# A change to a kernel

A Trainium2 kernel in Tile. Each change is traced through the code before it is run; then its result is given, and at the end why.

## The inputs

From the reference program:

~~~python
D_MODEL = 1024
BATCH = 1
SEQ = 256
DEPTH = 1
N_META = 16
BLOCK = 128
LEAD_PAD = BLOCK - N_META
SB_HEAD_DIM = 64
SB_WIDTH = D_MODEL // 2
SB_HEADS = SB_WIDTH // SB_HEAD_DIM
HG_HEAD_DIM = 128
HG_WIDTH = D_MODEL - SB_WIDTH
HG_HEADS = HG_WIDTH // HG_HEAD_DIM
MIX_WIDTH = SB_WIDTH + HG_WIDTH
IN_SPLITS = [SB_WIDTH, SB_WIDTH, SB_WIDTH, HG_WIDTH, HG_WIDTH, HG_WIDTH, HG_WIDTH]
IN_PROJ_WIDTH = sum(IN_SPLITS)
N_GROUPS = 4
EXPERTS_PER_GROUP = 8
N_EXPERTS = N_GROUPS * EXPERTS_PER_GROUP
TOP_K_IN_GROUP = 2
EXPERT_FF = D_MODEL // 2
MOE_BLOCK = 128
EPS = 1e-6
DEPTH_2 = 2
N_MEM = 256
HEAD_DIM = 64
MAIN_W = 3 * D_MODEL // 4
N_HEADS = MAIN_W // HEAD_DIM
MEM_HEADS = 4
MEM_W = D_MODEL - MAIN_W
MEM_HEAD_DIM = MEM_W // MEM_HEADS
MIX_W = MAIN_W + MEM_W
NSA_KV_HEADS = 1
NSA_KV_W = NSA_KV_HEADS * HEAD_DIM
CMP_LEN = 32
CMP_STRIDE = 16
CMP_HIDDEN = 4 * HEAD_DIM
SLC_BLOCK = 64
SLC_TOPK = 16
WINDOW = 512
NSA_Q_CHUNK = 64
FORCE_SCORE = 1.0e4
MOBA_BLOCK = 256
def setup_inputs(seed=0):
    out = dict(first_inputs(seed))
    for name, value in second_inputs(seed + 1).items():
        if name != "x":
            out[name + "_2"] = value
    return out
def setup_inputs(seed=0):
    import zlib
    import numpy as np
    out = dict(_drawn_inputs(seed))
    spreads = {}
    factors = {'hg_gain': 3.282,
     'g_ffn': 2.777,
     'b_router_group': 7.214,
     'b_router_expert': 6.059,
     'g_final': 2.701,
     'a_cmp_pe_k_2': 8.0,
     'a_cmp_w1_k_2': 3.085,
     'a_cmp_w2_k_2': 3.262,
     'a_cmp_pe_v_2': 6.098,
     'a_w_mem_kv_2': 2.828,
     'b_w_mem_kv_2': 2.88,
     'ffn_conv_b_2': 8.0}
    for name, (base, spread) in spreads.items():
        noise = np.random.default_rng([zlib.crc32(name.encode()), seed]).standard_normal(out[name].shape)
        drawn = base * np.exp(spread * noise) if base else spread * noise
        out[name] = jnp.asarray(drawn.astype(out[name].dtype))
    for name, factor in factors.items():
        out[name] = (out[name] * factor).astype(out[name].dtype)
    return out
~~~

## The kernel

This version passes the check below. Parts that the changes do not touch are left out, as marked.

~~~python
from contextlib import ExitStack
import numpy as np
import concourse.bass as bass
import concourse.tile as tile
from concourse import mybir
F32 = mybir.dt.float32
F32R = mybir.dt.float32r
I32 = mybir.dt.int32
U32 = mybir.dt.uint32
AF = mybir.ActivationFunctionType
ALU = mybir.AluOpType
AX = mybir.AxisListType
PSUM = bass.MemoryType.PSUM
DRAM = bass.MemoryType.DRAM
D = 1024
PA, PB = 24, 6
EPS = 1e-6
LEVELS = (64, 32, 16, 8, 4, 2, 1)
W_OUT = (0, 1, 4, 5, 6, 7, 2, 3)
def shape_consts():
    p = np.arange(128)[:, None] % 64
    j = np.arange(64)[None, :]
    lev = []
    for L in LEVELS[1:]:
        lev.append((p // (2 * L) == j // (2 * L)) & (p % (2 * L) < L) & (j % (2 * L) >= L))
    lev.append(p == j)
    return np.concatenate(lev, axis=1).astype(np.float32)
class Ctx:
    pass
def make(tc, I, out, tap):
    K = Ctx()
    nc = K.nc = tc.nc
    K.tc, K.I, K.out, K.tap = tc, I, out, tap
    def mm(o, a, b, start, stop):
        return nc.tensor.matmul(o, a, b, start=start, stop=stop, skip_group_check=True)
    def bank():
        return K.psp.tile([128, 512], F32, name="ps", tag="ps")
    def wtile():
        return K.ring.tile([128, 4096], F32, name="wt", tag="wt")
    def rpow(dst, src, scale, eps, on=nc.gpsimd):
        n = dst.shape[-1]
        on.tensor_scalar(out=dst, in0=src, scalar1=scale, scalar2=eps, op0=ALU.mult, op1=ALU.add)
        return nc.gpsimd.tensor_tensor(out=dst, in0=dst, in1=K.mhalf[:, 0:n], op=ALU.pow).ins
    def split(src, dims, dst=None, on=nc.vector):
        wh, wl = dst or (K.wsp.tile([128, 1024], F32R, name=n, tag=n) for n in ("wh", "wl"))
        n = 1
        for d in dims:
            n *= d
        wh, wl = [t[:, 0:n].rearrange("p (a b) -> p a b", a=dims[0]) for t in (wh, wl)]
        with ExitStack() as es:
            if K.nbehind:
                K.nbehind -= 1
                for i in K.behind:
                    es.enter_context(tc.issue_after(i))
            nc.scalar.copy(wh, src)
            on.tensor_tensor(out=wl, in0=src, in1=wh.bitcast(F32), op=ALU.subtract)
        return wh, wl
    def pulse(n):
        ps = bank()
        for _ in range(n):
            mm(ps[:, 0:128], K.ident, K.ident, True, True)
    K.nbehind = 0
    K.pulse = pulse
    K.mm, K.bank, K.wtile, K.rpow, K.split = mm, bank, wtile, rpow, split
    return K
def mixer(K):
    nc, tc, I, tap, mm, bank, rpow, split = K.nc, K.tc, K.I, K.tap, K.mm, K.bank, K.rpow, K.split
    ident, epsr, h = K.ident, K.epsr, K.h
    V = nc.vector
    p1 = ExitStack()
    a0 = p1.enter_context(tc.tile_pool(name="a0", bufs=1))
    p2 = ExitStack()
    a1 = p2.enter_context(tc.tile_pool(name="a1", bufs=1))
    early = ExitStack()
    e1 = early.enter_context(tc.tile_pool(name="e1", bufs=1))
# ... lines 76 to 84 stand in the diff
    prm = e1.tile([24, 128], F32, name="prm")
    rb = a1.tile([33, NH], F32, name="rb")
    oh = e1.tile([33, 384], F32, name="oh")
    V.memset(rb, 1e30)
    w_in = I["w_in"][0].rearrange("(k p) f -> p k f", p=128)
    w_out = I["w_out"][0].rearrange("(k p) f -> p k f", p=128)
    quarters = [w_in[:, :, 512 * s + 128 * c:512 * s + 128 * c + 128] if s not in (2, 5) else
                w_in[:, 2 * c:2 * c + 2, 512 * s:512 * s + 512] for s in (4, 3, 6, 0, 1, 2, 5) for c in range(4)]
    quarters += [w_out[:, k:k + 1] for k in W_OUT]
    qtile = K.wtile()
    views, loads = [], []
    def refill():
        n = len(views)
        if n < len(quarters):
            q = quarters[n]
            v = qtile[:, 1024 * (n % 4):1024 * (n % 4) + 1024].rearrange("p (a b) -> p a b", a=q.shape[1])
            loads.append(nc.sync.dma_start(v, q))
            views.append(v)
    def small(dst, src):
        nc.sync.dma_start(dst, src.rearrange("o (c p) -> (o c) p", p=128))
    refill()
    refill()
    small(prm[0:8], I["lb_logits"])
    refill()
    small(prm[8:12], I["sb_gain"])
    small(prm[12:16], I["hg_gain"])
    small(prm[16:24], I["g_ffn"])
    refill()
    nc.sync.dma_start(rb[0:32], I["rel_bias_2"])
    nc.sync.dma_start(oh, I["c_rel"])
    negtri = a1.tile([128, 128], F32, name="negtri")
    nc.gpsimd.memset(negtri, -1.0)
    nc.gpsimd.affine_select(out=negtri, in_=negtri, pattern=[[-1, 128]], compare_op=ALU.is_ge,
                            fill=0.0, base=0, channel_multiplier=1)
    negone = a1.tile([128, 128], F32, name="negone")
    V.memset(negone, -1.0)
    bd64 = a1.tile([128, 128], F32, name="bd64")
    V.memset(bd64, 0.0)
    V.memset(bd64[0:64, 0:64], 1.0 / 64)
    V.memset(bd64[64:128, 64:128], 1.0 / 64)
    o128 = a1.tile([128, 128], F32, name="o128")
    V.memset(o128, 1.0 / 128)
    ones = a1.tile([128, 128], F32, name="ones")
    V.memset(ones, 1.0)
    metri = a1.tile([128, 128], F32, name="metri")
    V.memset(metri, 0.0)
    am = a1.tile([128, 8, 32], F32, name="am")
    V.memset(am, 0.0)
    def weights():
        for n in range(28):
            v = views[n]
            yield split(v, v.shape[1:], on=nc.gpsimd if n == 0 else V), v
            if n < 20:
                refill()
            if n in (18, 21, 24):
                with tc.issue_after(loads[-1].ins):
                    K.fetch(n // 3 - 5)
        yield None
    stream = weights()
    pend = []
    def parts():
        pend.append(next(stream))
        return pend.pop(0)
    an = e1.tile([128, 2, D], F32, name="an")
    mq = e1.tile([16, D], F32, name="mq")
    ssq, rstd = ([a1.tile([128, 1], F32, name=f"{n}{t}") for t in range(3)] for n in ("ssq", "rstd"))
    V.memset(ssq[2], 1.0)
    gmix = a1.tile([128, 8], F32, name="gmix")
    par = a1.tile([128, 24], F32, name="par")
    sbg = par[:, 8:12]
    hgg = par[:, 12:16]
    ah = a0.tile([128, 8, 272], F32R, name="ah")
    al = a0.tile([128, 8, 272], F32R, name="al")
    ohr = a1.tile([33, 384], F32R, name="ohr")
    def factor(t):
        return rpow(rstd[t], ssq[t], 1.0 / D, EPS, V)
    def scale(t):
        V.tensor_scalar(out=an[:, t], in0=h[:, t], scalar1=rstd[t], scalar2=None, op0=ALU.mult)
    with tc.manual_schedule():
        K.pulse(PA)
# ... lines 165 to 178 stand in the diff
        pend.append(next(stream))
        pss = [bank() for _ in range(8)]
        for t in range(2):
            for k in range(8):
                ks = slice(128 * k, 128 * k + 128)
# ... lines 184 to 193 stand in the diff
                                    in_=negone[32 * j:32 * j + 32, 0:32], pattern=[[-1, 32]],
                                    compare_op=ALU.is_ge, fill=0.0, base=0, channel_multiplier=1)
            nc.gpsimd.affine_select(out=metri[32 * j:32 * j + 32, 32 * j:32 * j + 32],
                                    in_=metri[32 * j:32 * j + 32, 32 * j:32 * j + 32], pattern=[[0, 32]],
                                    compare_op=ALU.is_ge, fill=0.0, base=15, channel_multiplier=-1)
    am_ = nc.gpsimd.tensor_tensor(out=am[:, :, 0:16], in0=ah[:, :, 0:16].bitcast(F32), in1=al[:, :, 0:16].bitcast(F32),
                                  op=ALU.add)
    pp = bank()
    nc.tensor.transpose(pp[:, 0:24], prm, ident[0:24, 0:24])
    V.tensor_copy(par, pp[:, 0:24])
    V.tensor_copy(ohr, oh)
    early.close()
    with tc.issue_after(getattr(am_, "ins", am_)):
        early_loads(K, par[:, 16:24])
    mixh, mixl = ah[:, :, 16:272], al[:, :, 16:272]
    a2 = p2.enter_context(tc.tile_pool(name="a2", bufs=2))
    p3, p4 = ExitStack(), ExitStack()
    a3 = p3.enter_context(tc.tile_pool(name="a3", bufs=1, side="right"))
    a4 = p4.enter_context(tc.tile_pool(name="a4", bufs=1))
    lbx = a1.tile([128, 4], F32, name="lbx")
    lb = a1.tile([128, 4], F32, name="lb")
    omlb = a1.tile([128, 4], F32, name="omlb")
    V.tensor_tensor(out=lbx, in0=par[:, 0:4], in1=par[:, 4:8], op=ALU.subtract)
    nc.scalar.activation(lb, lbx, AF.Sigmoid)
    V.tensor_scalar(out=omlb, in0=lb, scalar1=-1.0, scalar2=1.0, op0=ALU.mult, op1=ALU.add)
    work = [[] for _ in range(11)] + [[lambda: biases(K, a1, rb, ohr)]]
    def fill():
        if work:
            for f in work.pop(0):
                f()
    def proj_T(c0, evac):
        n = 272 - c0
        for c in range(4):
            (wh, wl), _ = parts()
            po = bank()
            for k in range(8):
                mm(po[:, 0:n], wh[:, k], ah[:, k, c0:], k == 0, False)
                mm(po[:, 0:n], wh[:, k], al[:, k, c0:], False, False)
            for k in range(8):
                mm(po[:, 0:n], wl[:, k], ah[:, k, c0:], False, k == 7)
            evac(c, po[:, 0:n])
            fill()
    def proj_N(dst, dstm):
        V.memset(dstm, 0.0)
        po = [bank() for _ in range(2)]
        pm = bank()
        for kp in range(4):
            (wh, wl), wt = parts()
            for kk in range(2):
                k = 2 * kp + kk
                for t in range(2):
                    ts = slice(16 + 128 * t, 144 + 128 * t)
                    mm(po[t], ah[:, k, ts], wh[:, kk], k == 0, False)
                    mm(po[t], al[:, k, ts], wh[:, kk], False, False)
                    mm(po[t], ah[:, k, ts], wl[:, kk], False, k == 7)
                for j in range(4):
                    mm(pm[32 * j:32 * j + 32, 0:128], am[:, k], wt[:, kk, 128 * j:128 * j + 128], k == 0, k == 7)
            refill()
            if kp < 3:
                fill()
        for t in range(2):
            nc.scalar.copy(dst[:, t], po[t])
        for j in range(4):
            V.tensor_copy(dstm[32 * j:32 * j + 32, j], pm[32 * j:32 * j + 32, 0:128])
        fill()
    hk = a3.tile([128, 4, 256], F32, name="hk")
    hkm = a3.tile([128, 4, 16], F32, name="hkm")
    lf = a4.tile([128, 4, 272], F32, name="lf", tag="lf")
    bc = a3.tile([128, 4, 256], F32, name="bc", tag="bc")
    bcm = a3.tile([128, 4, 16], F32, name="bcm")
    hq = a3.tile([128, 4, 256], F32, name="hq")
    sg = a4.tile([128, 4, 256], F32, name="sg", tag="sg")
    def evac_f(c, po):
        s1 = a3.tile([128, 272], F32, name="s1", tag="kq", bufs=2)
        nc.scalar.activation(lf[:, c], po, AF.Sigmoid)
        nc.scalar.activation(s1, po, AF.Sigmoid, scale=-1.0)
        V.tensor_scalar(out=hkm[:, c], in0=s1[:, 0:16], scalar1=omlb[:, c:c + 1], scalar2=None, op0=ALU.mult)
        V.tensor_scalar(out=hk[:, c], in0=s1[:, 16:272], scalar1=omlb[:, c:c + 1], scalar2=None, op0=ALU.mult)
    last = []
    def evac_silu(dst):
        def f(c, po):
            last.append(nc.scalar.activation(dst[:, c], po, AF.Sigmoid))
            V.tensor_tensor(out=dst[:, c], in0=dst[:, c], in1=po, op=ALU.mult)
        return f
    proj_T(0, evac_f)
    proj_T(16, evac_silu(hq))
# ... lines 280 to 285 stand in the diff
    behind.enter_context(tc.issue_after(getattr(tab, "ins", tab)))
    hv = a4.tile([128, 2, 512], F32, name="hv", tag="hv")
    hvm = a4.tile([128, 4, 128], F32, name="hvm")
    kmA = a3.tile([128, 4, 32], F32, name="kmA")
    kmB = a3.tile([128, 4, 32], F32, name="kmB")
    SM = a4.tile([128, 256], F32, name="SM")
    SX = a4.tile([128, 4, 128], F32, name="SX")
    CS = a4.tile([128, 8, 64], F32, name="CS")
    st = {}
    def hg_scan():
        for c in range(4):
            nc.scalar.activation(lf[:, c], lf[:, c], AF.Ln, scale=omlb[:, c:c + 1], bias=lb[:, c:c + 1])
            for (dst, o, n) in ((bcm[:, c], 0, 16), (bc[:, c, 0:128], 16, 128), (bc[:, c, 128:256], 144, 128)):
                V.tensor_tensor_scan(out=dst, data0=ones[:, 0:n], data1=lf[:, c, o:o + n], initial=0.0,
                                     op0=ALU.mult, op1=ALU.add)
    def hg_inter():
        dec = a3.tile([128, 4], F32, name="dec")
        V.memset(kmA, 0.0)
        V.memset(kmB, 0.0)
        em = a3.tile([128, 4, 16], F32, name="em")
        V.tensor_tensor(out=em, in0=bcm[:, :, 15:16].to_broadcast([128, 4, 16]), in1=bcm, op=ALU.subtract)
        nc.scalar.activation(em, em, AF.Exp)
        V.tensor_tensor(out=kmA[:, :, 0:16], in0=hkm, in1=em, op=ALU.mult)
        nc.scalar.activation(dec.unsqueeze(2), bc[:, :, 127:128], AF.Exp)
        V.tensor_tensor(out=kmB[:, :, 0:16], in0=kmA[:, :, 0:16], in1=dec.unsqueeze(2).to_broadcast([128, 4, 16]),
                        op=ALU.mult)
        qi = st["qi"] = a3.tile([128, 4, 256], F32, name="qi", tag="kq", bufs=2)
        nc.scalar.activation(qi, bc, AF.Exp)
        V.tensor_tensor(out=qi, in0=qi, in1=hq, op=ALU.mult)
        kx = st["kx"] = a2.tile([128, 4, 128], F32, name="kx", tag="spe")
        V.tensor_tensor(out=kx, in0=bc[:, :, 127:128].to_broadcast([128, 4, 128]), in1=bc[:, :, 0:128], op=ALU.subtract)
        nc.scalar.activation(kx, kx, AF.Exp)
        V.tensor_tensor(out=kx, in0=kx, in1=hk[:, :, 0:128], op=ALU.mult)
    def hg_inter_mm():
        qi, kx = st["qi"], st["kx"]
        pm = bank()
        for hd in range(4):
            ms = slice(32 * hd, 32 * hd + 32)
            mm(pm[ms, 0:128], kmA[:, hd], qi[:, hd, 0:128], True, False)
            mm(pm[ms, 128:256], kmB[:, hd], qi[:, hd, 128:256], False, True)
        nc.scalar.copy(SM, pm[:, 0:256])
        px = bank()
        for hd in range(4):
            mm(px[:, 128 * hd:128 * hd + 128], kx[:, hd], qi[:, hd, 128:256], True, True)
        nc.scalar.copy(SX, px.rearrange("p (a b) -> p a b", a=4))
    def lev_prep(li):
        def f():
            L = LEVELS[li]
            nb = 1024 // (2 * L)
            kq = st[li] = a3.tile([128, 4, 256], F32, name="kq", tag="kq", bufs=2)
            v = kq.rearrange("p a (b i) -> p (a b) i", i=2 * L)
            b = bc.rearrange("p a (b i) -> p (a b) i", i=2 * L)
            hk3 = hk.rearrange("p a (b i) -> p (a b) i", i=2 * L)
            hq3 = hq.rearrange("p a (b i) -> p (a b) i", i=2 * L)
            V.tensor_tensor(out=v, in0=b, in1=b[:, :, L - 1:L].to_broadcast([128, nb, 2 * L]), op=ALU.subtract)
            nc.scalar.activation(v[:, :, 0:L], v[:, :, 0:L], AF.Exp, scale=-1.0)
            nc.scalar.activation(v[:, :, L:2 * L], v[:, :, L:2 * L], AF.Exp)
            V.tensor_tensor(out=v[:, :, 0:L], in0=v[:, :, 0:L], in1=hk3[:, :, 0:L], op=ALU.mult)
            V.tensor_tensor(out=v[:, :, L:2 * L], in0=v[:, :, L:2 * L], in1=hq3[:, :, L:2 * L], op=ALU.mult)
        return f
    def lev_mm(li):
        def f():
            ka, qa = (st[li], st[li]) if li < 7 else (hk, hq)
            ps = bank()
            for g in range(8):
                blk, hd = g // 4, g % 4
                o = 128 * blk
                if li == 0:
                    mm(ps[0:64, 64 * g:64 * g + 64], ka[:, hd, o:o + 64], qa[:, hd, o + 64:o + 128], True, True)
                else:
                    for j in range(2):
                        ks = slice(o + 64 * j, o + 64 * j + 64)
                        mm(ps[64 * j:64 * j + 64, 64 * g:64 * g + 64], ka[:, hd, ks], qa[:, hd, ks], True, True)
            p3 = ps.rearrange("p (a b) -> p a b", a=8)
            if li == 0:
                S2 = st["S2"] = a4.tile([128, 2, 4, 128], F32, name="S2", tag="lf")
                V.memset(S2[64:128, :, :, 0:64], 0.0)
                nc.scalar.copy(S2[0:64, :, :, 64:128].rearrange("p a b j -> p (a b) j"), p3[0:64])
                V.memset(CS, 0.0)
            else:
# ... lines 366 to 389 left out
    def softplus(z, n):
        e = a2.tile([128, 512], F32, name="spe", tag="spe")[:, 0:n]
        nc.scalar.activation(e, z, AF.Abs)
        nc.scalar.activation(e, e, AF.Exp, scale=-1.0)
        nc.scalar.activation(e, e, AF.Ln, bias=ones[:, 0:1])
        s = a2.tile([128, 512], F32, name="sps", tag="sps", bufs=4)
        V.scalar_tensor_tensor(out=s[:, 0:n], in0=z, scalar=0.0, in1=e, op0=ALU.max, op1=ALU.add)
# ... lines 397 to 477 left out
    def boost(n):
        K.boostp.append((K.boost.enter_context(tc.tile_pool(name=f"boost{len(K.boostp)}", bufs=n, side="right")), n))
    def hg_done():
        p3.close()
        K.boost, K.boostp = ExitStack(), []
# ... lines 483 to 500 left out
    p4.close()
# ... lines 502 to 504 left out
    behind.close()
    p2.close()
# ... lines 507 to 529 left out
    p1.close()
    K.wsp1.close()
def norm_mix(nc, bank, mm, pool, ob, avg, epsr, gains, gate, mixh, mixl, c0):
    sq = pool.tile([128, 512], F32, name="sq", tag="spe")
    nc.scalar.activation(sq, ob, AF.Square)
    def rest():
# ... lines 536 to 539 left out
        nc.scalar.activation(rs, rs, AF.Exp, scale=-0.5)
# ... lines 541 to 547 left out
        nc.vector.tensor_tensor(out=mixl[:, c0:c0 + 2], in0=r3, in1=mixh[:, c0:c0 + 2].bitcast(F32), op=ALU.subtract)
# ... lines 549 to 553 left out
    nc, I = K.nc, K.I
# ... lines 555 to 568 left out
    tiles = []
# ... lines 570 to 593 left out
    K.take, K.fetch = take, fetch
def moe(K):
    nc, tc, I, tap, mm, bank, rpow, take = K.nc, K.tc, K.I, K.tap, K.mm, K.bank, K.rpow, K.take
    ident, h = K.ident, K.h
    wg_d, wu_d, wd_d = (I[n][0] for n in ("w_expert_gate", "w_expert_up", "w_expert_down"))
    es = ExitStack()
    K.sp = K.ctx.enter_context(tc.tile_pool(name="sp", bufs=1))
    mp = es.enter_context(tc.tile_pool(name="mp", bufs=1))
    K.spare = mp
    K.fetch(K.RING + BOOST + 1)
    pre = ExitStack()
    mpre = pre.enter_context(tc.tile_pool(name="mpre", bufs=1))
    V = nc.vector
# ... lines 607 to 615 left out
    ssq = mpre.tile([128, 2], F32, name="mssq")
    rstd = mp.tile([128, 2], F32, name="mrstd")
# ... lines 618 to 620 left out
    for t in range(2):
        for hf in range(2):
            ps = bank()
            for k in range(4):
                nc.tensor.transpose(ps[:, 128 * k:128 * k + 128], h[:, t, 512 * hf + 128 * k:512 * hf + 128 * k + 128], ident)
# ... lines 626 to 630 left out
        nc.scalar.activation(junk, h[:, t], AF.Square, accum_out=ssq[:, t:t + 1])
        rpow(rstd[:, t:t + 1], ssq[:, t:t + 1], 1.0 / D, EPS)
    lg = mpre.tile([128, 2, 36], F32, name="lg")
    HV = [(slice(None), t, slice(512 * hf, 512 * hf + 512)) for t in range(2) for hf in range(2)]
    for o in HV:
        nc.scalar.activation(mh[o], h[o], AF.Copy, scale=rstd[:, o[1]:o[1] + 1])
    for t in range(2):
# ... lines 638 to 640 left out
        V.scalar_tensor_tensor(out=lg[:, t], in0=pl[:, 0:36], scalar=rstd[:, t:t + 1], in1=K.br, op0=ALU.mult, op1=ALU.add)
    tap("lg", lg)
    with tc.issue_after(a.ins):
        K.pulse(10)
    def rest(o):
        V.scalar_tensor_tensor(out=ml[o], in0=h[o], scalar=rstd[:, o[1]:o[1] + 1], in1=mh[o].bitcast(F32),
                               op0=ALU.mult, op1=ALU.subtract)
# ... lines 648 to 651 left out
    V.tensor_reduce(out=gmax, in_=gl, axis=AX.X, op=ALU.max)
    ge = sm("ge", 4)
    V.tensor_tensor(out=ge, in0=gl, in1=gmax.to_broadcast([128, 2, 4]), op=ALU.subtract)
    nc.scalar.activation(ge, ge, AF.Exp)
    pg = sm("pg", 1)
    V.tensor_reduce(out=pg, in_=ge, axis=AX.X, op=ALU.add)
    V.reciprocal(pg, pg)
    gi = sm("gi", 4)
    V.tensor_tensor(out=gi, in0=gl, in1=gmax.to_broadcast([128, 2, 4]), op=ALU.is_lt)
    V.scalar_tensor_tensor(out=gi, in0=gi, scalar=100.0, in1=iota[:, 0:4].unsqueeze(1).to_broadcast([128, 2, 4]),
                           op0=ALU.mult, op1=ALU.add)
    gsel = sm("gsel", 1)
    V.tensor_reduce(out=gsel, in_=gi, axis=AX.X, op=ALU.min)
    goh = sm("goh", 4)
    V.tensor_tensor(out=goh, in0=iota[:, 0:4].unsqueeze(1).to_broadcast([128, 2, 4]), in1=gsel.to_broadcast([128, 2, 4]),
                    op=ALU.not_equal)
    em = sm("em", 32)
    for t in range(2):
        V.scalar_tensor_tensor(out=em[:, t].rearrange("p (g e) -> p g e", g=4),
                               in0=goh[:, t].unsqueeze(2).to_broadcast([128, 4, 8]), scalar=-1e30,
                               in1=el[:, t].rearrange("p (g e) -> p g e", g=4), op0=ALU.mult, op1=ALU.add)
# ... lines 673 to 675 left out
        V.max(out=v8[:, t], in_=em[:, t])
        V.max_index(out=i8[:, t], in_max=v8[:, t], in_values=em[:, t])
# ... lines 678 to 681 left out
    V.tensor_tensor(out=e2, in0=v8[:, :, 1:2], in1=v8[:, :, 0:1], op=ALU.subtract)
    nc.scalar.activation(e2, e2, AF.Exp)
    V.tensor_scalar(out=gt[:, :, 0:1], in0=e2, scalar1=1.0, scalar2=None, op0=ALU.add)
    V.reciprocal(gt[:, :, 0:1], gt[:, :, 0:1])
    V.tensor_tensor(out=gt[:, :, 0:1], in0=gt[:, :, 0:1], in1=pg, op=ALU.mult)
    V.tensor_tensor(out=gt[:, :, 1:2], in0=gt[:, :, 0:1], in1=e2, op=ALU.mult)
# ... lines 688 to 690 left out
        V.tensor_tensor(out=oh4[:, t], in0=iota[:, 0:32].unsqueeze(1).to_broadcast([128, 2, 32]),
                        in1=idx[:, t].unsqueeze(2).to_broadcast([128, 2, 32]), op=ALU.is_equal)
    ohs = sm("ohs", 32)
    V.tensor_tensor(out=ohs, in0=oh4[:, :, 0], in1=oh4[:, :, 1], op=ALU.add)
# ... lines 695 to 700 left out
    with tc.issue_after(a.ins):
        K.pulse(8)
    rk = sm("rk", 64, pool=mp)
    for t in range(2):
        V.tensor_tensor(out=rk[:, t].rearrange("p (j e) -> p j e", j=2), in0=oh4[:, t],
                        in1=pr[:, 32 * t:32 * t + 32].unsqueeze(1).to_broadcast([128, 2, 32]), op=ALU.mult)
    rank = sm("rank", 2)
    V.tensor_reduce(out=rank, in_=rk.rearrange("p t (j e) -> p t j e", j=2), axis=AX.X, op=ALU.add)
    nofit = sm("nofit", 2, pool=mp)
    V.tensor_scalar(out=nofit, in0=rank, scalar1=float(CAP), scalar2=4096.0, op0=ALU.is_ge, op1=ALU.mult)
    slot = mp.tile([128, 2, 2], F32, name="slot")
    V.scalar_tensor_tensor(out=slot, in0=idx, scalar=float(CAP), in1=rank, op0=ALU.mult, op1=ALU.add)
# ... lines 713 to 717 left out
    pre.close()
    ms = ExitStack()
    m2 = ms.enter_context(tc.tile_pool(name="m2", bufs=1))
    def overflow():
# ... lines 722 to 724 left out
        with tc.If(flag != 0):
            with tc.tile_pool(name="ov", bufs=1) as ov:
                mT = [tmp("wh").rearrange("p (k t) -> p k t", k=4) for _ in range(2)]
                for t in range(2):
                    m = tmp("wh")
                    V.tensor_tensor(out=m, in0=mh[:, t].bitcast(F32), in1=ml[:, t].bitcast(F32), op=ALU.add)
                    for k in range(8):
                        ps = bank()
                        nc.tensor.transpose(ps[:, 0:128], m[:, k * 128:(k + 1) * 128], ident)
# ... lines 734 to 760 left out
    def gather(b):
# ... lines 762 to 772 left out
        if b == 0:
            with tc.issue_after(picked.ins):
# ... lines 775 to 783 left out
        for k2 in range(2):
# ... lines 785 to 792 left out
            for kk, c in ((2 * k2, 0), (2 * k2, 1), (2 * k2 + 1, 0), (2 * k2 + 1, 1)):
# ... lines 794 to 797 left out
                else:
                    nc.scalar.activation(xe[:, x], ps[:, 0:256], AF.Copy, scale=K.gfx[:, x:x + 1])
        ps = bank()
        for g in range(2):
            for t in range(2):
                nc.tensor.transpose(ps[:, 256 * g + 128 * t:256 * g + 128 * t + 128], gw[:, t, 128 * g:128 * g + 128], ident)
# ... lines 804 to 808 left out
    V.tensor_reduce(out=cmax, in_=pc[:, 0:32], axis=AX.X, op=ALU.max)
    over = mp.tile([128, 1], I32, name="over")
    V.tensor_scalar(out=over, in0=cmax, scalar1=float(CAP), scalar2=None, op0=ALU.is_gt)
    gov = mp.tile([128, 2, 32], F32, name="gov")
    V.scalar_tensor_tensor(out=nofit, in0=nofit, scalar=1.0 / 4096, in1=gt, op0=ALU.mult, op1=ALU.mult)
    for t in range(2):
        V.tensor_tensor(out=rk[:, t].rearrange("p (j e) -> p j e", j=2), in0=oh4[:, t],
                        in1=nofit[:, t].unsqueeze(2).to_broadcast([128, 2, 32]), op=ALU.mult)
    V.tensor_tensor(out=gov, in0=rk[:, :, 0:32], in1=rk[:, :, 32:64], op=ALU.add)
    cur = None
    for g in range(8):
# ... lines 820 to 832 left out
        if g == 0:
            later_pools(K)
            K.m2b = ms.enter_context(tc.tile_pool(name="m2b", bufs=1, side="right"))
# ... lines 836 to 839 left out
        V.tensor_tensor(out=hs, in0=hs, in1=pgu[1], op=ALU.mult)
        ph = bank()
        for k in range(4):
            nc.tensor.transpose(ph[:, 128 * k:128 * k + 128], hs[:, 128 * k:128 * k + 128], ident)
# ... lines 844 to 877 left out
    def tail(first):
# ... lines 879 to 887 left out
        def square(t, hf):
            A.activation(junk[:, 2 * hf:2 * hf + 2].rearrange("p a b -> p (a b)"), h[:, t, 512 * hf:512 * hf + 512], AF.Square, accum_out=ss[:, t, hf:hf + 1])
# ... lines 890 to 892 left out
        def factor(t):
            f = fr[:, t:t + 1]
            V.scalar_tensor_tensor(out=f, in0=ss[:, t, 1:2], scalar=1.0 / D, in1=ss[:, t, 0:1], op0=ALU.mult, op1=ALU.add)
            K.late = nc.gpsimd.tensor_tensor(out=f, in0=f, in1=K.mhalf[:, 0:1], op=ALU.pow).ins
            V.tensor_scalar(out=dg[:, t, 0:128], in0=ident, scalar1=f, scalar2=None, op0=ALU.mult)
# ... lines 898 to 903 left out
        def gain(ps, n, on):
# ... lines 905 to 909 left out
            else:
                for k in range(4):
                    A.activation(u[:, k], ps[:, 128 * k:128 * k + 128], AF.Copy, scale=g[:, k:k + 1])
# ... lines 913 to 917 left out
        def lo(u, t, hf):
            o = place(t, hf)
            return V.tensor_tensor(out=xl[o], in0=u, in1=xh[o].bitcast(F32), op=ALU.subtract)
        with tc.manual_schedule():
            K.pulse(2)
            down(w, 3, 0)
            K.pulse(2)
# ... lines 925 to 941 left out
            factor(0)
            square(1, 1)
            first[0]()
            K.pulse(5)
            p0, p1 = turn(0, 0), turn(0, 1)
            factor(1)
# ... lines 948 to 951 left out
            K.pulse(5)
# ... lines 953 to 962 left out
        K.behind = [a.ins, b.ins]
        ms.close()
        es.close()
# ... lines 966 to 993 left out
    nc, I, rs = K.nc, K.I, K.rs
    K.wr = rs.tile([128, 8, 36], F32, name="wr")
# ... lines 996 to 999 left out
    K.br = rs.tile([128, 36], F32, name="br")
    nc.gpsimd.dma_start(K.br[:, 0:4], I["b_router_group"].to_broadcast([128, 4]))
    nc.gpsimd.dma_start(K.br[:, 4:36], I["b_router_expert"].to_broadcast([128, 32]))
    K.gfx = K.con.tile([128, 8], F32, name="gfx")
    nc.gpsimd.dma_start(K.gfx.rearrange("p (k c) -> p k c", c=2), I["g_ffn"][0].rearrange("(k p c) -> p k c", p=128, c=2))
    K.gfT = K.con.tile([128, 8], F32, name="gfT")
    nc.vector.tensor_copy(K.gfT, gffT)
    K.pe = rs.tile([32, 128], F32, name="pe")
    nc.gpsimd.dma_start(K.pe[0:16], I["a_cmp_pe_k_2"][0].rearrange("(j l) d -> j (l d)", l=2))
    nc.gpsimd.dma_start(K.pe[16:32], I["a_cmp_pe_v_2"][0].rearrange("(j l) d -> j (l d)", l=2))
    K.cn = rs.tile([128, 2, 128], F32, name="cn")
# ... lines 1011 to 1016 left out
def biases(K, a1, rb, ohr):
    nc, mm, bank = K.nc, K.mm, K.bank
    K.scratch = K.dram.tile([NH, 128, 384], F32, name="skew")
# ... lines 1020 to 1022 left out
    nc.vector.tensor_tensor(out=rl, in0=rb, in1=rh.bitcast(F32), op=ALU.subtract)
    ps = bank()
# ... lines 1025 to 1029 left out
def prepare_small(K):
    nc, bank, ident, con = K.nc, K.bank, K.ident, K.con
    K.swap = con.tile([128, 128], F32, name="swap")
    with K.tc.issue_after(K.late):
        nc.gpsimd.tensor_copy(K.swap[:, 0:64], ident[:, 64:128])
        nc.gpsimd.tensor_copy(K.swap[:, 64:128], ident[:, 0:64])
    ps = bank()
    nc.tensor.transpose(ps[:, 0:32], K.pe, ident[0:32, 0:32])
    for i in range(2):
        nc.tensor.transpose(ps[:, 128 + 128 * i:256 + 128 * i], K.cn[:, i], ident)
    K.peT = con.tile([128, 2, 16], F32, name="peT")
    nc.vector.tensor_copy(K.peT, ps[:, 0:32].rearrange("p (a b) -> p a b", a=2))
    K.cw = con.tile([128, 2, 128], F32, name="cw")
    nc.vector.tensor_copy(K.cw, ps[:, 128:384].rearrange("p (a b) -> p a b", a=2))
def later_pools(K):
    tc, ctx = K.tc, K.ctx
    K.boost.close()
    K.small.close()
    pers = ctx.enter_context(tc.tile_pool(name="pers", bufs=1, side="right"))
    K.wsp = ctx.enter_context(tc.tile_pool(name="wsp", bufs=3, side="right"))
    K.Tn = pers.tile([128, NH, 256], F32, name="Tn")
    K.w2k = pers.tile([128, 2, 2, 64], F32, name="w2k")
    K.w2v = pers.tile([128, 2, 64], F32, name="w2v")
    K.sel = pers.tile([128, 64], F32, name="sel")
    K.kmT = [pers.tile([128, 2, 256], F32, name=f"kmT{i}") for i in range(2)]
    K.vm = [pers.tile([128, 2, 256], F32, name=f"vm{i}") for i in range(2)]
def prepare_mem(K, mn):
    nc, mm, bank, split, I = K.nc, K.mm, K.bank, K.split, K.I
    m2 = K.spare.tile([128, 2, 8, 256], F32R, name="mem2", tag="st")
    K.memh, K.meml = m2[:, 0], m2[:, 1]
    transpose_split(K, mn, K.memh, K.meml)
    def mem_kv(w, i):
        ps = bank()
# ... lines 1063 to 1065 left out
        ps = bank()
# ... lines 1067 to 1079 left out
    K.mem_kv = mem_kv
def transpose_split(K, src, dh, dl):
    nc = K.nc
    for k2 in range(4):
        ps = K.bank()
        for kk in range(2):
            for t in range(2):
                k = 2 * k2 + kk
                nc.tensor.transpose(ps[:, 256 * kk + 128 * t:256 * kk + 128 * t + 128], src[:, t, k * 128:(k + 1) * 128],
                                    K.ident)
        p3 = ps.rearrange("p (a b) -> p a b", a=2)
        nc.scalar.copy(dh[:, 2 * k2:2 * k2 + 2], p3)
        nc.vector.tensor_tensor(out=dl[:, 2 * k2:2 * k2 + 2], in0=p3, in1=dh[:, 2 * k2:2 * k2 + 2].bitcast(F32),
                                op=ALU.subtract)
def dense_T(K, w, xh, xl, out, parts=None):
# ... lines 1095 to 1099 left out
def second(K, tail):
    nc, tc, I, tap, mm, bank, split, rpow = K.nc, K.tc, K.I, K.tap, K.mm, K.bank, K.split, K.rpow
    ident, h, Tn = K.ident, K.h, K.Tn
    V = nc.vector
# ... lines 1104 to 1114 left out
    def inorder(v, s):
        with tc.issue_after(lds[-1].ins):
# ... lines 1117 to 1129 left out
    xh, xl, fr = tail((lambda: nc.scalar.copy(wh, wa),
                       lambda: V.tensor_tensor(out=wl, in0=wa, in1=wh.bitcast(F32), op=ALU.subtract)))
    es = ExitStack()
    K.lnp = es.enter_context(tc.tile_pool(name="lnp", bufs=1, side="right"))
    s2 = es.enter_context(tc.tile_pool(name="s2", bufs=2))
    def first_rest():
        gfin = K.lnp.tile([128, D], F32, name="gfin", tag="lng")
        with tc.issue_after(K.late):
# ... lines 1138 to 1149 left out
    def ln_rest(gb, bb, t):
        with tc.issue_after(K.late):
            nc.gpsimd.tensor_tensor(out=h[:, t], in0=h[:, t], in1=gb, op=ALU.mult)
            nc.gpsimd.tensor_tensor(out=h[:, t], in0=h[:, t], in1=bb, op=ALU.add)
    def layer_norm(po, gT, bT, ahead):
        ln = ExitStack()
        lp = ln.enter_context(tc.tile_pool(name="lp", bufs=4))
# ... lines 1157 to 1165 left out
        def z(t):
            for hf in range(2):
                s = h[:, t, HF[hf]]
                V.tensor_scalar(out=s, in0=s, scalar1=mv[t][:, 0:1], scalar2=rs[t], op0=ALU.subtract, op1=ALU.mult)
        def tr(t, hf):
            ps = bank()
            for k in range(4):
                nc.tensor.transpose(ps[:, 128 * k:128 * k + 128], h[:, t, 512 * hf + 128 * k:512 * hf + 128 * k + 128], ident)
            return ps
        def gain(ps, hf, on):
            u = lp.tile([128, 4, 128], F32, name="lnu", tag="lnu")
            for k in range(4):
# ... lines 1178 to 1182 left out
                else:
                    nc.scalar.activation(u[:, k], ps[:, 128 * k:128 * k + 128], AF.Identity, scale=g, bias=b)
# ... lines 1185 to 1187 left out
        def hi(u, t, hf, on=None):
            return (on.tensor_copy if on else nc.scalar.copy)(xh[place(t, hf)], u)
        def lo(u, t, hf, on=V):
            o = place(t, hf)
            return on.tensor_tensor(out=xl[o], in0=u, in1=xh[o].bitcast(F32), op=ALU.subtract)
        ahead()
        A = nc.scalar
        with tc.manual_schedule():
# ... lines 1196 to 1201 left out
            K.pulse(7)
# ... lines 1203 to 1209 left out
            K.pulse(8)
# ... lines 1211 to 1213 left out
            K.late = lo(u1, 0, 1, nc.gpsimd).ins
# ... lines 1215 to 1219 left out
        K.behind = [a.ins, b.ins]
        K.nbehind = 2
        ln.close()
    def final_norm(po, gb, bb):
        ov = K.out.rearrange("(t p) d -> p t d", p=128)
        for t in range(2):
# ... lines 1226 to 1234 left out
            for hs in HF:
                s = h[:, t, hs]
                V.scalar_tensor_tensor(out=s, in0=s, scalar=mv[:, 0:1], in1=gb[:, hs], op0=ALU.subtract, op1=ALU.mult)
                V.scalar_tensor_tensor(out=s, in0=s, scalar=rs, in1=bb[:, hs], op0=ALU.mult, op1=ALU.add)
                nc.sync.dma_start(ov[:, t, hs], s)
    def natural(po, parts, first, last, t):
        ts = slice(128 * t, 128 * t + 128)
        for hf in range(2):
            for ah, al, wh, wl in parts:
                mm(po[t][hf], ah[:, ts], wh[:, hf], first, False)
                mm(po[t][hf], al[:, ts], wh[:, hf], False, False)
                mm(po[t][hf], ah[:, ts], wl[:, hf], False, last and ah is parts[-1][0])
    tiles = {}
# ... lines 1248 to 1263 left out
    def layer(i, before):
        ls = ExitStack()
        at = ls.enter_context(tc.tile_pool(name="at", bufs=1))
        a2 = ls.enter_context(tc.tile_pool(name="at2", bufs=2))
        start = ExitStack()
        if i == 0:
            for ins in K.behind:
                start.enter_context(tc.issue_after(ins))
# ... lines 1272 to 1280 left out
        def o_pair(c, ps):
            nc.scalar.copy(mixh[:, c], ps)
            V.tensor_tensor(out=mixl[:, c], in0=ps, in1=mixh[:, c].bitcast(F32), op=ALU.subtract)
# ... lines 1284 to 1296 left out
        def mem_scores(c):
# ... lines 1298 to 1304 left out
            for u in range(2):
                V.tensor_reduce(out=mn[:, u], in_=z[u].rearrange("p (t m) -> p t m", t=2), axis=AX.X, op=ALU.min)
                for t in range(2):
                    nc.scalar.activation(P[u][:, t], z[u][:, 256 * t:256 * t + 256], AF.Exp, scale=-1.0,
                                         bias=mn[:, u, t:t + 1], accum_out=sm[:, u, t:t + 1])
# ... lines 1310 to 1314 left out
        def mem_values(c):
            P = units["m", c]
            PT = []
            for u in range(2):
                pt = bank()
                for mt in range(2):
                    for t in range(2):
                        o = 256 * mt + 128 * t
                        nc.tensor.transpose(pt[:, o:o + 128], P[u][:, t, 128 * mt:128 * mt + 128], ident)
# ... lines 1324 to 1353 left out
        def exps(c):
# ... lines 1355 to 1360 left out
            for u, b, t, z, n, j0 in tiles:
                o = P[u][:, b, 128 * t:128 * t + n]
                V.tensor_tensor_reduce(out=o, in0=z[u][:, n * b:n * b + n], in1=Tn[:, 2 * c + u, j0:j0 + n], scale=1.0,
                                       scalar=3e38, op0=ALU.add, op1=ALU.min, accum_out=mn[:, u, b, t:t + 1])
                nc.scalar.activation(o, o, AF.Exp, scale=-1.0, bias=mn[:, u, b, t:t + 1], accum_out=sm[:, u, b, t:t + 1])
# ... lines 1366 to 1377 left out
        def values(c, between=lambda part: None):
            P = units[c][0]
            ob = units["o", c] = bank()
            for b in range(nbr):
                PT = []
                for u in range(2):
                    pt = bank()
                    for x in range(3):
                        nc.tensor.transpose(pt[:, 128 * x:128 * x + 128], P[u][:, b, 128 * x:128 * x + 128], ident)
# ... lines 1387 to 1418 left out
        if i == 0:
# ... lines 1420 to 1423 left out
            with tc.issue_after(lds[-1].ins):
# ... lines 1425 to 1430 left out
            def dense2(a, o):
# ... lines 1432 to 1435 left out
                V.tensor_tensor(out=wl.rearrange("p (k b f) -> p k b f", k=8, b=2), in0=v,
                                in1=wh.bitcast(F32).rearrange("p (k b f) -> p k b f", k=8, b=2), op=ALU.subtract)
# ... lines 1438 to 1473 left out
            start.close()
# ... lines 1475 to 1480 left out
            for t in range(2):
                nc.tensor.transpose(pt[:, 128 * t:128 * t + 128], vT[:, 128 * t:128 * t + 128], ident)
# ... lines 1483 to 1486 left out
            for t in range(2):
                nc.tensor.transpose(pg[:, 36 * t:36 * t + 36], gT[:, 128 * t:128 * t + 128], ident[0:36, 0:36])
# ... lines 1489 to 1548 left out
            for t in range(2):
                n, j0 = (7, 159) if t == 0 else (15, 31)
                pt = bank()
                for g3 in range(3):
                    nc.tensor.transpose(pt[:, 128 * g3:128 * g3 + 128], zc[:, g3, 128 * t:128 * t + 128], ident)
# ... lines 1554 to 1562 left out
                V.tensor_tensor(out=P, in0=mn.unsqueeze(2).to_broadcast([128, NH, n]), in1=P, op=ALU.subtract)
# ... lines 1564 to 1574 left out
            for g3 in range(3):
                for t in range(2):
                    o = 256 * (g3 % 2) + 128 * t
                    nc.tensor.transpose(pcs[g3 // 2][:, o:o + 128],
                                        Pc[:, t, 4 * g3:4 * g3 + 4].rearrange("p h n -> p (h n)"), ident)
# ... lines 1580 to 1660 left out
        ls.close()
        layer_norm(po, K.cw[:, i, 88:96], K.cw[:, i, 96:104], lambda: ffn_ahead(i))
        return lngb
    def ffn(i, before):
        fs = ExitStack()
        s3 = fs.enter_context(tc.tile_pool(name="s3", bufs=2))
# ... lines 1667 to 1676 left out
        with tc.manual_schedule():
# ... lines 1678 to 1681 left out
            for f in range(NF + 1):
# ... lines 1683 to 1685 left out
                if prev is not None:
# ... lines 1687 to 1691 left out
                    V.tensor_tensor(out=gl, in0=c, in1=gh.bitcast(F32), op=ALU.subtract)
# ... lines 1693 to 1725 left out
        fs.close()
# ... lines 1727 to 1731 left out
    before = None
    for i in range(2):
        before = layer(i, before)
        before = ffn(i, before)
    es.close()
def build(tc, I, out, tap=None):
    ctx = ExitStack()
    K = make(tc, I, out, tap or (lambda name, ap: None))
    nc = tc.nc
    with ctx:
        con = K.con = ctx.enter_context(tc.tile_pool(name="con", bufs=1))
        K.RING = 4
        K.ring = ctx.enter_context(tc.tile_pool(name="ring", bufs=K.RING))
        K.psp = ctx.enter_context(tc.tile_pool(name="psp", bufs=8, space=PSUM))
        K.dram = ctx.enter_context(tc.tile_pool(name="dr", bufs=1, space=DRAM))
        K.h = con.tile([128, 2, D], F32, name="h")
        K.ident = con.tile([128, 128], F32, name="ident")
        nc.gpsimd.memset(K.ident, 1.0)
        nc.gpsimd.affine_select(out=K.ident, in_=K.ident, pattern=[[1, 128]], compare_op=ALU.is_equal,
                                fill=0.0, base=0, channel_multiplier=-1)
        K.epsr = con.tile([128, 1], F32, name="epsr")
        nc.vector.memset(K.epsr, EPS)
        K.mhalf = con.tile([128, 4], F32, name="mhalf")
        nc.gpsimd.memset(K.mhalf, -0.5)
        K.ctx = ctx
        K.wsp1 = ExitStack()
        K.wsp = K.wsp1.enter_context(tc.tile_pool(name="wsp1", bufs=3))
        K.small = ExitStack()
        K.rs = K.small.enter_context(tc.tile_pool(name="rs", bufs=1, side="right"))
        mixer(K)
        second(K, moe(K))
_INS = [
    'x', 'meta_tokens', 'lb_logits', 'g_mix', 'w_in', 'sb_gain', 'hg_gain', 'w_out', 'g_ffn', 'w_router_group',
# ... lines 1765 to 1785 left out
~~~

## The check

Each version is built for the chip and then run in the instruction-level simulator with its race detector on. The run must end, and the outputs must be finite and agree with the reference within bounds. A version can fail by a data race, a semaphore race, a deadlock, NaN or inf, wrong values, a read of memory that it has not written, or a refusal by the build. The simulator fills memory that was never written with NaN and refuses most reads of bytes that still belong to an earlier tile. Tile gives a tile its slot at its first write; tiles of one tag take their slots in the order in which the code first writes them, while other ready work may be reordered; a deadlock over slots is found when the kernel is built.

## Change 1, to the kernel above

~~~diff
--- before.py
+++ after.py
@@ -76,9 +76,9 @@
     meta = e1.tile([16, D], F32, name="meta")
     xin = I["x"][0].rearrange("(t p) d -> p t d", p=128)
     nc.sync.dma_start(h[:, 0], xin[:, 0])
+    nc.scalar.dma_start(meta, I["meta_tokens"])
     nc.scalar.dma_start(h[:, 1], xin[:, 1])
     nc.scalar.preload_act_table_set("sigmoid_and_others")
-    nc.sync.dma_start(meta, I["meta_tokens"])
     expert_stream(K)
     gm = e1.tile([8, 128], F32, name="gm")
     nc.sync.dma_start(gm, I["g_mix"].rearrange("o (c p) -> (o c) p", p=128))
@@ -165,14 +165,13 @@
         V.tensor_tensor_reduce(out=mq, in0=meta, in1=meta, scale=1.0, scalar=0.0, op0=ALU.mult, op1=ALU.add,
                                accum_out=ssq[2][0:16])
         factor(2)
+        for t in range(2):
+            nc.scalar.activation(an[:, t], h[:, t], AF.Square, accum_out=ssq[t])
+        factor(0)
+        V.tensor_scalar(out=meta, in0=meta, scalar1=rstd[2][0:16], scalar2=None, op0=ALU.mult)
         pp = bank()
         nc.tensor.transpose(pp[:, 0:8], gm, ident[0:8, 0:8])
-        K.pulse(PB)
-        for t in range(2):
-            nc.scalar.activation(an[:, t], h[:, t], AF.Square, accum_out=ssq[t])
         V.tensor_copy(gmix, pp[:, 0:8])
-        V.tensor_scalar(out=meta, in0=meta, scalar1=rstd[2][0:16], scalar2=None, op0=ALU.mult)
-        factor(0)
         scale(0)
         K.late = factor(1)
         scale(1)
@@ -184,10 +183,15 @@
                 if t == 0:
                     nc.tensor.transpose(pss[k][:, 0:16], meta[:, ks], ident[0:16, 0:16])
                 nc.tensor.transpose(pss[k][:, 16 + 128 * t:144 + 128 * t], an[:, t, ks], ident)
+            if t == 0:
+                K.pulse(PB)
         for k in range(8):
-            nc.scalar.activation(ah[:, k], pss[k][:, 0:272], AF.Copy, scale=gmix[:, k:k + 1])
-            V.scalar_tensor_tensor(out=al[:, k], in0=pss[k][:, 0:272], scalar=gmix[:, k:k + 1],
-                                   in1=ah[:, k].bitcast(F32), op0=ALU.mult, op1=ALU.subtract)
+            a = nc.scalar.activation(ah[:, k], pss[k][:, 0:272], AF.Copy, scale=gmix[:, k:k + 1])
+            b = V.scalar_tensor_tensor(out=al[:, k], in0=pss[k][:, 0:272], scalar=gmix[:, k:k + 1],
+                                       in1=ah[:, k].bitcast(F32), op0=ALU.mult, op1=ALU.subtract)
+    begun = ExitStack()
+    for i in (a, b):
+        begun.enter_context(tc.issue_after(i.ins))
     with tc.issue_after(K.late):
         for j in range(4):
             nc.gpsimd.affine_select(out=metri[32 * j:32 * j + 32, 32 * j:32 * j + 32],
@@ -280,6 +284,7 @@
     proj_T(16, evac_silu(sg))
     cmk = a3.tile([128, 7, 64], F32, name="cmk")
     nc.sync.dma_start(cmk, I["c_lev"].rearrange("p (l j) -> p l j", l=7))
+    begun.close()
     with tc.issue_after(getattr(last[-1], "ins", last[-1])):
         tab = nc.scalar.preload_act_table_set("natural_log_exp_and_others")
     behind = ExitStack()
~~~

### Trace

1. Hunks in order.
 - Hunk 1: the load of `meta` ([16, 1024], pool e1) moves from the sync queue to the scalar queue, ahead of the load of `h[:, 1]`.
 - Hunk 2: the two Square activations (writing `an` and `ssq[t]`), `factor(0)` and the scaling of `meta` move ahead of the `gm` transpose. `K.pulse(PB)` is removed from between that transpose and the squares.
 - Hunk 3: `K.pulse(PB)`, PB = 6, is put inside `for t in range(2)`, after the `t == 0` group of transposes. It touches tag "ps" of pool `psp`, 8 slots. The results of the ACT and Vector evacuations are kept as `a` and `b`, and a stack `begun` opens `tc.issue_after` on both.
 - Hunk 4: `begun.close()` after the `c_lev` load, before the table preload.

2. Hunk 1. Does `meta` get its bytes before the first read? `V.tensor_tensor_reduce(out=mq, in0=meta, in1=meta, ...)` reads the tile that the DMA writes whole. Tile orders that read behind the DMA's completion by tile tracking, whichever queue issues it. The DMA is a plain copy without cast or transpose, and the Trainium skill's DMA page allows that form from ACT as HWDGE. The tile is declared on the line above the moved call. This closes.

3. Hunk 2, data order. `an[:, t]` is first a junk output of Square, then overwritten by `scale(t)`, with `in0=h[:, t]`; that is a tracked write after write. `factor(0)` reads `ssq[0]`, written by the Square's `accum_out`, now above it. The `meta` scaling reads `rstd[2][0:16]`, written by `factor(2)`, which stays above. `gmix` is copied from `pp` after the transpose and read only by the evacuations.

4. Hunk 2, queue order within the manual schedule. Vector order is now: reduce of `meta`, affine of `factor(2)`, affine of `factor(0)`, scaling of `meta`, copy of `gmix`, `scale(0)`, affine of `factor(1)`, `scale(1)`. GpSimd runs the powers for 2, 0, 1. Each Vector wait is on an earlier power, an ACT Square, or the `gm` transpose. PE reaches that transpose after `K.pulse(PA)` without needing Vector results printed later. No loop of waits arises here.

5. Hunk 3, slots of tag "ps". `K.psp` is created with `bufs=8`, and `bank()` makes a [128, 512] F32 tile, 2 KiB per partition, one bank. So 8 slots are all of PSUM. The lines `pss = [bank() for _ in range(8)]` only name tiles; a slot is taken at the first write.
 - t = 0, k = 0: the transpose of `meta` writes `pss[0][:, 0:16]`; slot taken, then columns 16:144 of it.
 - t = 0, k = 4: `pss[4]` takes the fifth.
 - t = 0, k = 7: `pss[7]` takes the eighth. Any earlier "ps" tile (the PA pulse, `pp`) must already have been released for these to be written, which is possible: `pp` ends at the `gmix` copy, which does not depend on the `pss` transposes.
 After k = 7 all 8 slots belong to `pss[0..7]`.

6. What does the pulse need? `pulse(n)` begins with `ps = bank()` and then runs `mm(ps[:, 0:128], K.ident, K.ident, True, True)` 6 times. That is a ninth tile of the tag, and its first write needs a freed slot. Can one of `pss[0..7]` be freed by then? The last accesses of `pss[k]` are `nc.scalar.activation(ah[:, k], pss[k][:, 0:272], ...)` and the `scalar_tensor_tensor` into `al[:, k]`. Both read columns 0:272, and columns 144:272 are written by the transposes at t = 1 (16 + 128 = 144, up to 272). So the release of `pss[0]` depends on the t = 1, k = 0 transpose, which the code writes after the pulse.

7. Could PE run the t = 1 transposes ahead of the pulse? The loop is indented inside `with tc.manual_schedule():`, opened before `K.pulse(PA)`. Under that block the written order is the engine's order. The transposes and the pulse are all TensorE matmuls, and the Trainium skill's TensorE page says matmuls stay in program order; only weight loads are pulled ahead. The chain is therefore: pulse matmul waits for the release of `pss[0]`; that release waits for the ACT and Vector reads; those wait for the t = 1, k = 0 transpose; that transpose is behind the pulse on PE. The cycle is closed. In the version before, the pulse stood ahead of the `pss` writes, with only `pp` and itself live, so no slot was short.

8. Might the pulse reuse one of the eight banks without waiting? `bank()` always makes a fresh tile with the shared tag, and a fresh tile gets a slot only from a released one. No line frees a `pss` tile early. The cycle stands whatever value PB has, since one write suffices. At t = 1 no pulse runs, so t = 0 alone decides.

9. Hunk 3, `begun`. Instructions on ACT and Vector traced later are queued behind `a` and `b`, the k = 7 evacuations. These are later in the code than `a` and `b`, and the ones needed by `a` and `b` (Squares, scales, `gmix`) were traced before. The `affine_select` block and `am_` run on GpSimd, so they get no edge from these two contexts. No reverse edge appears.

10. Hunk 4. `begun.close()` comes before `tab` and before `behind` is opened; the inner `issue_after` blocks in between are `with` blocks that end on their own. `proj_T` and its `split` calls run while `begun` is open, and their ACT and Vector work only gains an order that the data already gives or that points forward. The new local names `a`, `b` do not collide with a printed later read in `mixer`. This closes.

11. Weighing. Data order, `meta`, and the `begun` edges close. The one fault is the ninth "ps" tile while eight are live: the PE order puts its write before the transposes whose readers would free a slot. It is met on every schedule that keeps the written order inside the manual block, and a deadlock over slots is found at build. The remaining doubt is only whether the manual block holds PE order strictly. The forecast is a deadlock over PSUM slots.

Verdict before the run: it deadlocks (chance of passing: 8 in 100).

### Result

The version deadlocked.

~~~text
DeadlockException: Deadlock detected!
Tile ps_212 (needed by I-213, InstMatmult from kernel.py::35) is waiting for a slot of tag 'ps' (without tag= or offset=, a tile's tag is its name) of pool 'psp' (bufs=8); all of that tag's slots are held by ps_188, ps_189, ps_190, ps_191, ps_192, ps_193, ps_194, ps_195.
If the tiles on a line above must be live at the same time, raise bufs= for their tag or give some of them another tag.
  line 1787, in kernel: with tile.TileContext(nc) as tc:
~~~

## Trying a fix

Steps 5 to 7 found it: `ps_188` to `ps_195` are `pss[0..7]`, and `ps_212`, wanted by the matmul I-213, is the ninth tile, from `K.pulse(PB)`. The repair must give that pulse an output without a new slot; `pss[7]` has columns that nothing reads.

~~~diff
--- before.py
+++ after.py
@@ -56,8 +56,9 @@
             on.tensor_tensor(out=wl, in0=src, in1=wh.bitcast(F32), op=ALU.subtract)
         return wh, wl
-    def pulse(n):
-        ps = bank()
+    def pulse(n, o=None):
+        if o is None:
+            o = bank()[:, 0:128]
         for _ in range(n):
-            mm(ps[:, 0:128], K.ident, K.ident, True, True)
+            mm(o, K.ident, K.ident, True, True)
     K.nbehind = 0
     K.pulse = pulse
@@ -185,5 +186,5 @@
                 nc.tensor.transpose(pss[k][:, 16 + 128 * t:144 + 128 * t], an[:, t, ks], ident)
             if t == 0:
-                K.pulse(PB)
+                K.pulse(PB, pss[7][:, 272:400])
         for k in range(8):
             a = nc.scalar.activation(ah[:, k], pss[k][:, 0:272], AF.Copy, scale=gmix[:, k:k + 1])
~~~

The pulse keeps its place and takes no slot, so eight tiles suffice. Its output, columns 272:400, lies inside the 512 of the bank and outside 0:272, which the evacuations read. Its start flag clears written-bits of that bank but no data, and the later transposes accumulate onto nothing. All these writes are TensorE's, in queue order. The remaining risk is a second fault behind the `begun` edges, which reach left-out lines. Chance of passing: 88 in 100.

The patched version passed the check.

The pass confirms that the pulse can write into `pss[7]`, so the build no longer needs a ninth slot; the patched version was not run on a chip. The patch cures the fault and keeps the pulse between the two groups of transposes. It gives up only the pulse's own tile, and adds no order, since the `t == 1` transposes of `pss[7]` already stood behind the pulse. The try's "The repair must give that pulse an output without a new slot" is too strong: it holds only while the pulse keeps its new place, since a pulse written ahead of the first `pss` write, as before the change, may take a slot of its own. No single hunk of the change was tested alone.

## Why change 1 failed

The deciding rule comes from the message and the code: the first write of a new tile needs a free slot of its tag, and a slot cannot come free while its tile still waits for an access that is ordered behind that write. Before the change, the pulse drew its tile before any tile of `pss` was written, so slots were left and its release depended on nothing behind it.

On a chip. The build stops while the instructions are being ordered, so no program exists and nothing reaches a chip.

The trace in hindsight. The forecast was right. Steps 5 to 7 decided it, and they hold.

Step 2 is false in "declared on the line above the moved call": the `meta` tile is declared three lines above it, with `xin` and the `h[:, 0]` load between; its closing holds.

Step 4 is false in "Each Vector wait is on an earlier power, an ACT Square, or the `gm` transpose": the first Vector instruction of its list, the reduce of `meta`, waits on the DMA that loads `meta`; that load waits on none of these, so the step's closing holds.

Step 8 is false in "The cycle stands whatever value PB has": PB = 0 issues no matmul, hence no first write; any PB of 1 or more closes the cycle, and here it is 6. Its "a fresh tile gets a slot only from a released one" is too wide, since a slot that was never taken serves as well; here all eight are held, so the closing holds.

Step 7 took it that `tc.manual_schedule()` keeps written order, which the printed code does not define; the deadlock fits that, and so answers the doubt left in step 11.

To carry over. When a call that takes a fresh tile is moved between the first writes of a full set of same-tag tiles and their last uses, and the order is fixed, as by a manually ordered block, count the live tiles against `bufs` and check that a release does not depend on instructions behind the call.
